# A change to a kernel

A Trainium2 kernel in Tile. Each change is traced through the code before it is run; then its result is given, and at the end why.

## The inputs

From the reference program:

~~~python
D_MODEL = 1024
BATCH = 1
SEQ = 512
DEPTH = 1
DEC_BATCH = 8
DEC_SEQ = 8
PAST_LEN = 1024
PAGE_SIZE = 128
N_HEADS_A = 4
HEAD_DIM_A = 128
WIDTH_A = N_HEADS_A * HEAD_DIM_A
N_HEADS_B = 8
HEAD_DIM_B = 64
WIDTH_B = N_HEADS_B * HEAD_DIM_B
MIX_WIDTH = WIDTH_A + WIDTH_B
CONV_WIDTH = 4
CONV_CH = 3 * WIDTH_A
DELTA_CHUNK = 64
DILATED_PATTERNS = ((128, 1), (512, 4), (2048, 16))
MAX_WINDOW = 2048
Q_BLOCK = 128
D_FF = 4 * D_MODEL
NORM_EPS = 1e-6
SPLIT_SIZES = (3 * WIDTH_A, WIDTH_A, N_HEADS_A, N_HEADS_A, WIDTH_B, WIDTH_B, WIDTH_B)
PROJ_COLS = sum(SPLIT_SIZES)
kernel_name = "hymba_gdn_dilated_swa_step"
_drawn_inputs = setup_inputs
def setup_inputs(seed: int = 0) -> dict:
    key = jax.random.key(seed)
    ks = jax.random.split(key, 20)
    wbuf = min(MAX_WINDOW, PAST_LEN)
    f32 = jnp.float32
    dt = jnp.exp(jax.random.uniform(ks[10], (DEPTH, N_HEADS_A), f32, np.log(1e-3), np.log(1e-1)))
    return {
        "x_prompt": jax.random.normal(ks[0], (BATCH, SEQ, D_MODEL), f32),
        "x_sample": jax.random.normal(ks[1], (DEC_BATCH, DEC_SEQ, D_MODEL), f32),
        "cache_swa_k": jax.random.normal(ks[2], (DEPTH, DEC_BATCH, wbuf, N_HEADS_B, HEAD_DIM_B), f32),
        "cache_swa_v": jax.random.normal(ks[3], (DEPTH, DEC_BATCH, wbuf, N_HEADS_B, HEAD_DIM_B), f32),
        "state_delta": 0.1 * jax.random.normal(ks[4], (DEPTH, DEC_BATCH, N_HEADS_A, HEAD_DIM_A, HEAD_DIM_A), f32),
        "state_conv": jax.random.normal(ks[5], (DEPTH, DEC_BATCH, CONV_WIDTH - 1, CONV_CH), f32),
        "norm1_g": 1.0 + 0.05 * jax.random.normal(ks[6], (DEPTH, D_MODEL), f32),
        "w_in": jax.random.normal(ks[7], (DEPTH, D_MODEL, PROJ_COLS), f32) * D_MODEL ** -0.5,
        "conv_w": jax.random.normal(ks[8], (DEPTH, CONV_WIDTH, CONV_CH), f32) * CONV_WIDTH ** -0.5,
        "a_log": jnp.log(jax.random.uniform(ks[9], (DEPTH, N_HEADS_A), f32, 1.0, 16.0)),
        "dt_bias": dt + jnp.log(-jnp.expm1(-dt)),
        "delta_norm_g": 1.0 + 0.05 * jax.random.normal(ks[11], (DEPTH, HEAD_DIM_A), f32),
        "q_norm_g": 1.0 + 0.05 * jax.random.normal(ks[12], (DEPTH, HEAD_DIM_B), f32),
        "k_norm_g": 1.0 + 0.05 * jax.random.normal(ks[13], (DEPTH, HEAD_DIM_B), f32),
        "w_o": jax.random.normal(ks[14], (DEPTH, MIX_WIDTH, D_MODEL), f32) * MIX_WIDTH ** -0.5,
        "norm2_g": 1.0 + 0.05 * jax.random.normal(ks[15], (DEPTH, D_MODEL), f32),
        "w_up": jax.random.normal(ks[16], (DEPTH, D_MODEL, D_FF), f32) * D_MODEL ** -0.5,
        "w_down": jax.random.normal(ks[17], (DEPTH, D_FF, D_MODEL), f32) * D_FF ** -0.5,
    }
def setup_inputs(seed=0):
    import zlib
    import numpy as np
    out = dict(_drawn_inputs(seed))
    spreads = {}
    factors = {'q_norm_g': 8.0, 'delta_norm_g': 2.756}
    for name, (base, spread) in spreads.items():
        noise = np.random.default_rng([zlib.crc32(name.encode()), seed]).standard_normal(out[name].shape)
        drawn = base * np.exp(spread * noise) if base else spread * noise
        out[name] = __import__('jax').numpy.asarray(drawn.astype(out[name].dtype))
    for name, factor in factors.items():
        out[name] = (out[name] * factor).astype(out[name].dtype)
    return out
~~~

## The kernel

This version passes the check below. Parts that the changes do not touch are left out, as marked.

~~~python
from collections import deque
from contextlib import ExitStack
import numpy as np
import concourse.bass as bass
import concourse.tile as tile
from concourse import mybir
from concourse._compat import with_exitstack
F32 = mybir.dt.float32
F32R = mybir.dt.float32r
AF = mybir.ActivationFunctionType
OP = mybir.AluOpType
AX = mybir.AxisListType
D, SEQ, NB, TS, PAST = 1024, 512, 8, 8, 1024
NT = SEQ + NB * TS
KT = D // 128
HA, DA, HB, DB = 4, 128, 8, 64
CC = 3 * HA * DA
# ... lines 18 to 21 left out
TT = [(0, 128), (128, 128), (256, 128), (384, 128), (512, 64)]
PATTERNS = ((128, 1), (512, 4), (2048, 16))
KROWS = [r for r in range(512) if r % 16 < TS] + list(range(512, PAST))
NK = len(KROWS)
# ... lines 26 to 32 left out
def _consts():
# ... lines 34 to 37 left out
    par, h2, qi = (p // 16) % 2, (p // 8) % 2, p % 8
# ... lines 39 to 41 left out
    for bp in range(4):
# ... lines 43 to 47 left out
    same = (tok[:, None] // 8) == (tok[None, :] // 8)
# ... lines 49 to 67 left out
_OFF, _NC = _offsets()
# ... lines 69 to 72 left out
class Flow:
# ... lines 74 to 80 left out
        self.biases = {None: 0, "fill": 60}
    def add(self, gen, bias=None, fill=False):
        self.tasks.append(Task(gen, self.now, bias, fill))
# ... lines 84 to 88 left out
    def at(self, t):
        c = self.cur
        self.do(lambda: setattr(c, "t", max(c.t, t)))
    def join(self, mark):
        c = self.cur
        self.do(lambda: setattr(c, "t", max(c.t, c.marks[mark])))
    def spawn(self, gen, bias=None):
        self.do(lambda: self.add(gen, bias))
# ... lines 97 to 147 left out
    def run(self):
        while self.tasks:
            best, key = None, None
# ... lines 151 to 157 left out
            for c in self.tasks:
                if c.queue:
                    s = self.start(c)
                    bias = self.biases[c.bias]
                    if best is None or s + bias < key:
                        best, key, at = c, s + bias, s
# ... lines 164 to 169 left out
def hymba_step(ctx: ExitStack, tc: tile.TileContext, a):
    nc = tc.nc
    fl = Flow()
    done = set()
    PSUM = bass.MemoryType.PSUM
    cap, live, pools, home = {}, {}, {}, {}
# ... lines 176 to 179 left out
    def get(use, shape, name, dt=F32):
        k = home[use]
        free = lambda: live[use] < cap[use] and live[k] < cap[k]
        while not free():
            yield free
        live[use] += 1
        live[k] += 1
        return pools[k].tile(shape, dt, name=name, tag=k, bufs=cap[k])
    def rel(*uses):
        def go():
            for u in uses:
                live[u] -= 1
                live[home[u]] -= 1
        fl.do(go)
    def sig(x):
        fl.do(lambda: done.add(x))
# ... lines 196 to 202 left out
    def mm(out, lhsT, rhs, start, stop, share=1):
        n = size(rhs) * (1 if rhs.dtype == F32R else 4)
        cost = max(n / 2.4 + 3, 108) if rhs.dtype == F32R else max(n / 2.4 + 4, 160 if n > 64 else 97)
        cost = cost if share == 1 else cost / share + 15
        fl.op("PE", (cost, n / share * lhsT.shape[0] / 128),
              lambda: nc.tensor.matmul(out, lhsT, rhs, start=start, stop=stop, skip_group_check=True))
    def tr(out, in_, k):
        fl.op("PE", (97, 230), lambda: nc.tensor.transpose(out, in_, ident[:k, :k]))
    def act(out, in_, func=AF.Copy, bias=0.0, scale=1.0, accum=None, mark=None, extra=0):
        cost = (51 if on_psum(in_) else 93) + size(in_) / 1.2 + extra
        cost += (93 if accum is not None else 0) + (93 if ap(bias) or ap(scale) else 0)
        fl.op("ACT", cost, lambda: nc.scalar.activation(out, in_, func, bias=bias, scale=scale,
                                                        accum_out=accum), mark)
# ... lines 216 to 218 left out
    def tt(out, x, y, op, mark=None):
        dve(lambda: nc.vector.tensor_tensor(out, x, y, op=op), out, x, mark=mark)
    def ts(out, x, s1, s2, op0, op1=None):
        k = {} if op1 is None else {"op1": op1}
        dve(lambda: nc.vector.tensor_scalar(out, x, s1, s2, op0=op0, **k), out, x, 61 if ap(s1) else 0, True)
    def stt(out, x, s, y, op0, op1, mark=None):
        dve(lambda: nc.vector.scalar_tensor_tensor(out, x, s, y, op0=op0, op1=op1), out, x,
            61 if ap(s) else 0, mark=mark)
    def cp(out, x, mark=None):
        dve(lambda: nc.vector.tensor_copy(out, x), out, x, 0, True, mark)
    def red(out, x):
        dve(lambda: nc.vector.tensor_reduce(out, x, axis=AX.X, op=OP.add), out, x)
    def recip(out, x):
        dve(lambda: nc.vector.reciprocal(out, x), out, x, size(x) * 7)
    def reduce2(out, x, y, scale, init, op0, op1, acc):
        dve(lambda: nc.vector.tensor_tensor_reduce(out, x, y, scale, init, op0, op1, accum_out=acc), out, x)
    def add_min(out, x, y, m):
        reduce2(out, x, y, -1.0, NEG * -4.0, OP.add, OP.min, m)
    def dot(out, x, y, acc):
        reduce2(out, x, y, 1.0, 0.0, OP.mult, OP.add, acc)
# ... lines 239 to 247 left out
    def dma(dst, src, mark=None):
        fl.op("SP", 4 * size(dst) * dst.shape[0] / 360.0, lambda: nc.sync.dma_start(dst, src), mark)
    go_on = lambda t: None
    f = lambda t: t.bitcast(F32)
    cpool = ctx.enter_context(tc.tile_pool(name="consts", bufs=1))
    bpool = ctx.enter_context(tc.tile_pool(name="big", bufs=6))
    kpool = ctx.enter_context(tc.tile_pool(name="mid", bufs=13))
    upool = ctx.enter_context(tc.tile_pool(name="low", bufs=16))
    ppool = ctx.enter_context(tc.tile_pool(name="ps", bufs=8, space=PSUM))
    dram = ctx.enter_context(tc.tile_pool(name="dr", bufs=1, space=bass.MemoryType.DRAM))
# ... lines 258 to 269 left out
    BIG, MID, ROW = [128, KT, NT], [128, 1040], [128, 612]
    ct = lambda shape, name, dt=F32: cpool.tile(shape, dt, name=name, tag=name, bufs=1)
    ctile = {"cp": ct([128, _NC["cp"]], "cp"), "c": ct([128, _NC["c"]], "c")}
    C = {k: ctile[w][:, o:o + n] for k, (w, o, n) in _OFF.items() if w in ctile}
    ident, ones = C["ident"], C["ones"]
# ... lines 275 to 291 left out
    for kind, c in order:
# ... lines 293 to 345 left out
        dma(ctile["cp"], a["cp"], go_on)
# ... lines 347 to 408 left out
    small = lambda shape, name, n=4: cpool.tile(shape, F32, name=name, tag=name, bufs=n)
    vn = [now("u", [m, 512], f"vn{t}") for t, (o, m) in enumerate(TT)]
    qkT = now("big", [128, 2, 4, NT], "qkT")
# ... lines 412 to 442 left out
    def proj_a():
        for g, n, kk in GROUPS:
            ps = []
            nch = KT // kk
            for i in range(nch):
                wh, wl = yield from take(chunk[g, i])
                for t, (o, m) in enumerate(TT):
                    if i == 0:
                        ps.append((yield from get("pa", [128, 512], "pa")))
                    for j in range(kk):
                        k = i * kk + j
                        if g == "q1":
# ... lines 455 to 457 left out
                            fl.at(xk[w][1])
                        w_h, w_l = wh[:, j * n:(j + 1) * n], wl[:, j * n:(j + 1) * n]
                        if t < 4:
                            x_h, x_l = xh[:, k, o:o + m], xl[:, k, o:o + m]
                            mm(ps[t][:, :n], x_h, w_h, k == 0, False)
                            mm(ps[t][:, :n], x_h, w_l, False, False)
                            mm(ps[t][:, :n], x_l, w_h, False, k == KT - 1)
                        else:
                            mm(ps[t][:, :n], xs2[:, k], w_h, k == 0, False)
                            mm(ps[t][:, :n], xs2[:, k], w_l, False, k == KT - 1)
                        if j % 2:
                            yield 0
                    if i == nch - 1:
                        fl.spawn(take_a(g, t, n, ps[t]))
# ... lines 472 to 474 left out
    def qk_norm(w, t):
        o, m = TT[t]
        x = nat.pop((w, t))
        s = yield from get("sq", [128, 512], "sqn")
        act(s[:m], x[:m], AF.Square)
        ss = small([128, 16], "ss", 10)
# ... lines 481 to 484 left out
        ts(ss[:m, :8], ss[:m, :8], rq1[:m, t:t + 1], EPS, OP.mult, OP.add)
        pow_m_half(ss[:m, 8:], ss[:m, :8], 8)
        yield 0
        ts(ss[:m, 8:], ss[:m, 8:], rs1[:m, t:t + 1], None, OP.mult)
        x3 = x[:m].rearrange("p (h d) -> p h d", d=DB)
        tt(x3, x3, ss[:m, 8:, None].to_broadcast([m, 8, DB]), OP.mult)
        yield 0
        p = yield from get("pt", [128, 4, 128], "qkt")
        for i in range(4):
            tr(p[:, i, :m], x[:m, i * 128:(i + 1) * 128], m)
        rel("nat")
        act(qkT[:, 0 if w == "q" else 1, :, o:o + m], p[:, :, :m], scale=gq8 if w == "q" else C["gk"])
        rel("pt")
        sig((w, t))
    def store_k():
        yield lambda: all(("k", t) in done for t in range(5))
        dma(a["kT"], qkT[:, 1])
# ... lines 502 to 513 stand in the diff
            live["unit"] += 1
            fl.spawn(unit(n), "unit")
            yield 0
    def unit(u):
        p, i = units[u]
        n = (i + 1) * 128
        rows = slice(0, 64), slice(64, 128)
        e = yield from get("ex", MID, "e")
        e = [e[:, h * 512:h * 512 + n] for h in range(2)]
        sm = small([128, 2, 4], "sm", 8)
# ... lines 524 to 526 left out
        for h in range(2):
            ps.append((yield from get("s", [128, 512], "sc")))
        sig(("s", u))
        for h in range(2):
            mm(ps[h][:, :n], qkT[rows[h], 0, p, i * 128:(i + 1) * 128], qkT[rows[h], 1, p, :n], True, True)
        yield 0
        for h in range(2):
            add_min(e[h], ps[h][:, :n], spb["t"][:, 512 - n:], sm[:, h, 0:1])
            rel("s")
            yield 0
        for h in range(2):
            act(e[h], e[h], AF.Exp, sm[:, h, 0:1], -1.0, sm[:, h, 1:2])
        yield 0
        recip(sm[:, :, 2:3], sm[:, :, 1:2])
        eT = yield from get("e", [128, 2, 4, 128], "eT")
        for h in range(2):
            ts(e[h], e[h], sm[:, h, 2:3], None, OP.mult)
# ... lines 544 to 546 left out
            pt = yield from get("pt", [128, 4, 128], "ptp")
            for j in range(i + 1):
                tr(pt[:, j], e[h][:, j * 128:(j + 1) * 128], 128)
            yield 0
            act(eT[:, h, :i + 1], pt[:, :i + 1])
            rel("pt")
# ... lines 553 to 558 left out
        for j in range(i + 1):
            for h in range(2):
                mm(pvs[p][rows[h], i], vn[j][:, (2 * p + h) * 64:(2 * p + h + 1) * 64],
# ... lines 562 to 564 left out
        fl.do(lambda: live.update(unit=live["unit"] - 1, ud=live["ud"] + 1))
        if i == 3:
            yield 0
            mh, ml = mob["t"][:, 0, p, :512], mob["t"][:, 1, p, :512]
            o = pvs.pop(p).rearrange("p a b -> p (a b)")
            act(mh, o)
# ... lines 571 to 596 stand in the diff
                r = slice(h2 * 64, h2 * 64 + 64)
                c = par * 16 + h2 * 8
                for b in range(par, NB, 2):
                    cp(qbd[r, :, b, c:c + 8], qkT[r, 0, :, 512 + b * 8:520 + b * 8], go_on)
# ... lines 601 to 685 stand in the diff
    UW = 604
    def gemm(wh, wl, x_h, x_l, nk, stride, off, after, need=None):
        for hf, (c0, c1) in enumerate(HALF):
            p = yield from get("g", [128, 288], "pg")
            for j in range(nk):
                s = slice(j * stride + off, j * stride + off + 128)
                if need and need(j, hf) not in done:
                    yield lambda: need(j, hf) in done
                mm(p, wh[:, s], x_h[:, j, c0:c1], j == 0, False)
                mm(p, wh[:, s], x_l[:, j, c0:c1], False, False)
                mm(p, wl[:, s], x_h[:, j, c0:c1], False, j == nk - 1)
                yield 0
            fl.spawn(after(hf, p))
    def proj_b():
        yield lambda: "proj_a" in done
        cap["wr"] = 2
        sil["qk"] = yield from get("big", [128, 8, NT], "silqk")
# ... lines 703 to 708 stand in the diff
                fl.spawn(conv(c, u, y), "conv")
                yield from gemm(wh, wl, xh, xl, KT, 128, 0, lambda hf, p: conv_in(c, hf, p, u))
            else:
                fl.spawn(gate(c - 12, y), "conv")
                yield from gemm(wh, wl, xh, xl, KT, 128, 0, lambda hf, p: gate_in(c - 12, hf, p))
# ... lines 714 to 716 left out
    def dest(kind, h):
        if kind < 2:
            return sil["qk"][:, 2 * h + kind]
        return sil["vz"][:, h if kind == 2 else 4 + h]
# ... lines 721 to 723 left out
    def conv_in(c, hf, p, u):
        yield lambda: "rbc" in done
        if hf == 0:
            tt(u[:, 3:291], p, rbc[:, :288], OP.mult)
        else:
            tt(u[:, 291:515], p[:, :224], rbc[:, 288:512], OP.mult)
            tt(smp(u)[:, :, 3:], by8(p[:, 224:]), by8(rbc[:, 512:]), OP.mult)
            sig(("u", c))
        rel("g")
    def conv(c, u, y):
        h, kind = divmod(c, 3)
        ct_ = kind * HA + h
# ... lines 736 to 739 left out
        w = C["cw"][:, ct_ * 4:ct_ * 4 + 4]
        act(y[:, :600], u[:, 0:600], scale=w[:, 0:1])
        for i in range(1, 4):
            yield 0
            stt(y[:, :600], u[:, i:i + 600], w[:, i:i + 1], y[:, :600], OP.mult, OP.add)
# ... lines 745 to 749 left out
        d = dest(kind, h)
        stt(d[:, :512], u[:, :512], 1.0, y[:, :512], OP.add, OP.mult)
        stt(by8(d[:, 512:]), smp(u)[:, :, :8], 1.0, smp(y)[:, :, :8], OP.add, OP.mult)
# ... lines 753 to 783 left out
        act(t0, t0, AF.Exp, scale=-1.0)
# ... lines 785 to 813 left out
    dl = dram.tile([16, 129, 128], F32, name="dl")
    dT = dram.tile([16, 129, 128], F32, name="dT")
    dU = dram.tile([16, 129, 128], F32, name="dU")
    sl = dram.tile([4, 65, 64], F32, name="sl")
    sU = dram.tile([4, 65, 64], F32, name="sU")
    def dap(t, ap_, off=0):
        return bass.AP(tensor=t.tensor, offset=t.offset + off, ap=ap_)
    def zero_fill():
# ... lines 822 to 825 left out
        for t in (dT, dU):
            dma(dap(t, [[2064, 128], [129, 16], [1, 129]]), z[:, None, :].to_broadcast([128, 16, 129]))
            yield 8000
        dma(dap(sU, [[130, 128], [1, 129]]), z)
        dma(dap(sU, [[130, 128], [1, 1]], 129), z[:, 0:1])
        rel("k")
    def gains():
        yield 2600
        ts(gq8, C["gq"], DB ** -0.5, None, OP.mult)
        ts(dgh, C["dg"], 0.5, None, OP.mult)
    chunks = lambda x: x.rearrange("p (c d) -> p c d", d=128)
    kd, L, Vb, Tm, U, AT, S = ([None] * HA for _ in range(7))
    dx = {}
    ssk, ssq, s1, s2n, sv, rk, tq, brk = (ct([128, HA, 5], n) for n in ("ssk", "ssq", "s1", "s2n", "sv", "rk", "tq", "brk"))
    sso, ro = ct([128, 5, HA], "sso"), ct([128, 5, HA], "ro")
    nc.gpsimd.memset(ssk, 1.0)
    nc.gpsimd.memset(ssq, 1.0)
    Es, dlt = [None] * HA, []
    def head_decay(h):
        yield lambda: "decay" in done
        E = yield from get("E", [128, NT], "E")
        p = yield from get("d", [128, 4, 128], "pgr")
        for c in range(4):
            tr(p[:, c], G[:, c, h:h + 1].to_broadcast([128, 128]), 128)
        ps = yield from get("x", [64, 64], "pgs")
        tr(ps, G[:64, 4, h:h + 1].to_broadcast([64, 64]), 64)
        yield 0
        E4, E1 = chunks(E[:, :512]), E[:64, 512:]
        tt(E4, p, G[:, :4, h:h + 1].to_broadcast([128, 4, 128]), OP.subtract)
        ts(E1, ps, G[:64, 4, h:h + 1], None, OP.subtract)
        rel("d", "x")
        yield 0
        for q, sc in ((AF.Abs, 1.0), (AF.Exp, -1.0)):
            act(E4, E4, q, scale=sc)
            act(E1, E1, q, scale=sc)
        Es[h] = E
        sig(("E", h))
    def head_scores(h):
        yield lambda: all(("conv", i, h) in done for i in range(2)) and ("E", h) in done
        qT, kT = sil["qk"][:, 2 * h], sil["qk"][:, 2 * h + 1]
# ... lines 866 to 892 stand in the diff
        tt(s1[:, h], brk[:, h], rk[:, h], OP.mult)
        for c in range(4):
            stt(E4[:, c], kk[:, c], s1[:, h, c:c + 1], E4[:, c], OP.mult, OP.mult)
        stt(E1, sb[:, 0], s1[:64, h, 4:5], E1, OP.mult, OP.mult)
# ... lines 897 to 903 stand in the diff
        pool_tt(at4, at4, C["mu"][:, None, :].to_broadcast([128, 4, 128]), OP.mult)
        pool_tt(AT[h][:64, 512:], AT[h][:64, 512:], C["mus"][:64], OP.mult)
        stt(s2n[:, h], s1[:, h], -1.0, eG[:, :, h], OP.mult, OP.mult)
        ts(sv[:, h], brk[:, h], 0.5, None, OP.mult)
        sig(("at", h))
    def delta_start():
        yield lambda: "proj_b" in done
        cap.update(g=2, d=5)
        fl.biases.update(unit=0)
# ... lines 913 to 919 stand in the diff
            L[h] = chunks(big0[:, 2560 + h * 512:3072 + h * 512])
# ... lines 921 to 933 stand in the diff
        qT, kT, vT = sil["qk"][:, 2 * h], sil["qk"][:, 2 * h + 1], sil["vz"][:, h]
        part = lambda x, c: x[:, c * 128:(c + 1) * 128]
        bc = lambda x: x.to_broadcast([128, 4, 128])
        p = yield from get("d", [128, 4, 128], "pvt")
        for c in range(4):
            tr(p[:, c], part(vT, c), 128)
        pss = yield from get("d", [64, 3, 128], "pss")
        for i, x in enumerate((kT, qT, vT)):
            tr(pss[:, i], x[:, 512:], 128)
        yield 0
        tt(Vb[h][:, :4], p, bc(sv[:, h, :4, None]), OP.mult)
        rel("d")
        sig(("vt", h))
        act(kd[h][:64, 4], pss[:, 0], scale=eGl[:64, 4, h:h + 1])
        act(Vb[h][:64, 4], pss[:, 2], scale=sv[:64, h, 4:5])
        scr = yield from get("t", [128, 128], "scr")
        act(scr[:64], pss[:, 1], AF.Square, accum=ssq[:64, h, 4:5])
# ... lines 951 to 954 left out
        for c in range(4):
            tr(p[:, c], part(kT, c), 128)
        yield 0
        tt(kd[h][:, :4], p, bc(eGl[:, :4, h:h + 1]), OP.mult)
# ... lines 959 to 962 left out
        for c in range(4):
            tr(p[:, c], part(qT, c), 128)
        yield 0
        for c in range(4):
            act(scr, p[:, c], AF.Square, accum=ssq[:, h, c:c + 1])
        rel("d", "t")
        ts(tq[:, h], ssq[:, h], 128 * EPS, 512 * EPS * EPS, OP.mult, OP.add)
        sig(("tq", h))
    def substitution(nb, n, src, buf):
# ... lines 972 to 974 left out
        fl.at(max(dlt))
        dma(lb, src)
        yield 0
        ts(lb, lb, -1.0, None, OP.mult)
        for i in range(1, n):
            tt(pr[:, :i, :i], lb[:, i:i + 1, :i].to_broadcast([nb, i, i]),
# ... lines 981 to 983 left out
        cp(Ut, T.rearrange("p a b -> p b a"))
        return T, Ut
    def sub_sample():
        yield lambda: all(("L", h) in done for h in range(HA))
# ... lines 988 to 990 left out
        T, Ut = yield from substitution(32, 8, dap(sl, blocks), [smp[:32, i * 64:(i + 1) * 64] for i in range(4)])
        dma(dap(sU, blocks), Ut)
        yield 0
        dma(dx["Us"], dap(sU, [[64, 64], [65 * 64, HA], [1, 64]]))
        sig("Us")
    def sub_prompt():
        yield lambda: ("L", 2) in done
# ... lines 998 to 1001 left out
        yield lambda: all(("L", h) in done for h in range(HA))
        blocks = [[16 * 129, 128], [128, 16], [1, 16]]
        T, Ut = yield from substitution(128, 16, dap(dl, blocks), buf)
        yield 0
        dma(dap(dT, blocks), T, "dT")
# ... lines 1007 to 1021 stand in the diff
        for _ in range(2):
            y = yield from get("k", MID, "Y")
            pool_set(y[:, :1024], 0.0)
            fl.do(lambda y=y: YS.append(y))
# ... lines 1026 to 1032 stand in the diff
        fl.at(ut[h])
        flat = lambda x: x.rearrange("p c d -> p (c d)")
        T, Uf, Tf = Tm[h], flat(U[h]), flat(Tm[h])
        for s in (16, 32, 64):
            blk = lambda x, o: x.rearrange("p (n o s) -> p n o s", o=2, s=s)[:, :, o, :]
            py = yield from get("d", [128, 4, 64], "py")
            for c in range(4):
                mm(py[:, c], L[h][:, c], blk(U[h][:, c], 1), True, True)
            yield 0
            ym = C[f"ym{s}"]
            n = 64 // s
            if s < 64:
                y0 = 0 if s == 16 else 512
                Y = chunks(ys[:, y0:y0 + 512])
                tt(blk(ys[:, y0:y0 + 512], 1).rearrange("p (c n) s -> p c n s", c=4),
                   py.rearrange("p c (n s) -> p c n s", s=s),
                   ym.rearrange("p (n s) -> p n s", s=s)[:, None].to_broadcast([128, 4, n, s]), OP.mult)
            else:
                Y = yield from get("t", [128, 4, 64], "Y64")
                tt(Y, py, ym[:, None, :].to_broadcast([128, 4, 64]), OP.mult)
            rel("d")
            yield 0
            pu = yield from get("d", [128, 2, 4, 64], "pu")
            for c in range(4):
                mm(pu[:, 0, c], T[:, c], blk(Y[:, c], 1) if s < 64 else Y[:, c], True, True)
            if s < 64:
                for c in range(4):
                    mm(pu[:, 1, c], Y[:, c], blk(T[:, c], 0), True, True)
            else:
                rel("t")
            yield 0
            for i, x in enumerate((Uf, Tf)[:2 if s < 64 else 1]):
                d = blk(x, 1 - i)
                tt(d, d, pu[:, i].rearrange("p c (n s) -> p (c n) s", s=s), OP.subtract)
            rel("d")
            yield 0
        fl.do(lambda: YS.append(ys))
        sig(("U", h))
# ... lines 1071 to 1075 left out
    def chain(h):
        yield lambda: ("U", h) in done and ("vb", h) in done
        qT, kT = sil["qk"][:, 2 * h], sil["qk"][:, 2 * h + 1]
        qs, vv = (dx["qv"][:, i + h * 128:i + h * 128 + 128] for i in (0, 512))
        for c in range(4):
            o = Vb[h][:, c]
            s = slice(c * 128, (c + 1) * 128)
            p = yield from get("d", [128, 4, 128], "ch")
            if c:
                mm(p[:, 0], kT[:, s], S[h], True, False)
                mm(p[:, 1], qT[:, s], S[h], False, False)
                yield 0
                act(qs, p[:, 1], scale=eG[:, c, h:h + 1], mark="qs")
                stt(o, p[:, 0], s2n[:, h, c:c + 1], o, OP.mult, OP.add)
                yield 0
            mm(p[:, 2], U[h][:, c], o, c == 0, False)
# ... lines 1092 to 1094 left out
            mm(p[:, 3], kd[h][:, c], vv, False, False)
            mm(p[:, 0], AT[h][:, s], vv, True, True)
            yield 0
            if c:
                stt(S[h], S[h], eGL[:, c, h:h + 1], p[:, 3], OP.mult, OP.add)
                tt(o, p[:, 0], qs, OP.add, "o")
            else:
                cp(S[h], p[:, 3])
                cp(o, p[:, 0], "o")
            fl.spawn(chain_end(c, h))
            yield 0
        dma(a["delta_prompt"][h], S[h])
        sig(("chain", h))
    def sample_start():
        yield lambda: "C" in done
        kq = yield from get("k", MID, "kq")
        dx["kq"] = kq[:, :1024].rearrange("p (b c) -> p b c", b=NB)
        pool_set(kq[:, :1024], 0.0)
        sig("ss")
# ... lines 1114 to 1119 stand in the diff
            yield lambda: ("cs", h - 1) in done
# ... lines 1121 to 1135 stand in the diff
        sig(("cs", h))
        o = Vb[h][:64, 4]
        if h:
            yield lambda: ("sn", h - 1) in done
        yield 0
        stt(o, p[:64, 0], s2n[:64, h, 4:5], o, OP.mult, OP.add)
        act(qs, p[64:, 0], mark="qs")
        pool_tt(SO, SO, eGLs[:, :, h:h + 1].to_broadcast([128, NB, 128]), OP.mult, "so")
        yield 0
        mm(p[:64, 2], Us[:, h], o, True, True)
# ... lines 1146 to 1148 left out
        mm(p[:64, 3], AT[h][:64, 512:], vv, True, True)
        yield 0
        stt(o, qs, eG[:64, 4, h:h + 1], p[:64, 3], OP.mult, OP.add)
# ... lines 1152 to 1154 left out
        fl.join("so")
        for i in range(2):
            vbd = yield from get("t", [64, 4, 128], "vbd")
            tt(vbd, vv[:, None, :].to_broadcast([64, 4, 128]),
               C["oh8"][:64, 4 * i:4 * i + 4, None].to_broadcast([64, 4, 128]), OP.mult)
            yield 0
            ps = yield from get("d", [128, 512], "sn")
            mm(ps, kd[h][:64, 4], vbd, True, True)
            rel("t")
            yield 0
            d = SO[:, 4 * i:4 * i + 4]
            tt(d, d, ps.rearrange("p (b v) -> p b v", b=4), OP.add)
            rel("d")
        sig(("sn", h))
        dma(a["delta_sample"][:, h], SO)
        rel("so")
    def head_out(c):
        n = 128 if c < 4 else 64
        yield lambda: all(("o", c, h) in done and ("tq", h) in done for h in range(HA)) and "moa" in dx
        moa = dx["moa"]
        o = dx["VB"][:, c]
        v = small([128, HA], "vo", 5)
        stt(v[:n], sso[:n, c], 1.0 / DA, tq[:n, :, c], OP.mult, OP.add)
# ... lines 1178 to 1180 left out
        tt(m[:n], o[:n], ro[:n, c, :, None].to_broadcast([n, HA, 128]), OP.mult)
        yield 0
        p = yield from get("d", [128, HA, 128], "po")
        for h in range(HA):
            tr(p[:, h, :n], m[:n, h], n)
        yield 0
        cols = slice(c * 128, c * 128 + n)
        stt(m[:, :, :n], p[:, :, :n], dgh, sil["vz"][:, 4:8, cols], OP.mult, OP.mult)
        rel("d")
        act(moa[:, 0, :, cols], m[:, :, :n])
        tt(moa[:, 1, :, cols], m[:, :, :n], f(moa[:, 0, :, cols]), OP.subtract)
        rel("t")
        sig(("out", c))
    def after_front():
        yield lambda: all(("conv", k, h) in done and ("gate", h) in done for k in range(3) for h in range(HA))
        dma(a["conv"], cvo)
# ... lines 1197 to 1203 stand in the diff
        dx["moa"] = yield from get("big", [128, 2, 4, NT], "moa", F32R)
    def after_delta():
        yield lambda: all(("chain", h) in done and ("sn", h) in done for h in range(HA))
        rel("k", "k", "u", "u", "u", "u", "u", "big", "big")
        yield lambda: all(("out", c) in done for c in range(5))
        rel("big")
        cap.update(g=6, wr=4, wh=3, wl=3)
        sig("delta")
    h1, hx, st2, rest = [None] * KT, {}, {}, {}
# ... lines 1213 to 1219 stand in the diff
            h1[m] = x
            sig(("res", m))
            yield 0
    def after_o(m, hf, p, last):
        if ("res", m) not in done:
            yield lambda: ("res", m) in done
        fl.at(rest[m])
        c0, c1 = HALF[hf]
        x = h1[m][:, c0:c1]
        tt(x, p, x, OP.add)
# ... lines 1230 to 1232 left out
        g = C["g2"][:, m:m + 1]
# ... lines 1234 to 1236 left out
        stt(hx["l"][:, m, c0:c1], x, g, f(xh_), OP.mult, OP.subtract)
# ... lines 1238 to 1248 left out
    def proj_o():
        yield lambda: "prompt_attn" in done and "sample_attn" in done
        for kh in (1, 0):
            if kh:
                x = mob["t"]
# ... lines 1254 to 1268 left out
    def stats2():
# ... lines 1270 to 1273 left out
        recip(R2, R2)
# ... lines 1275 to 1278 left out
    def relu2(c, i, hf, p):
# ... lines 1280 to 1283 left out
        stt(r, p, 0.0, st2["R"][:, c0:c1], OP.max, OP.mult)
        stt(q, p, 0.0, r, OP.max, OP.mult)
        rel("g")
        act(hid[c][:, 0, i, c0:c1], q)
        tt(hid[c][:, 1, i, c0:c1], q, f(hid[c][:, 0, i, c0:c1]), OP.subtract)
        rel("rq")
        sig(("hid", c, i, hf))
    def add_down(m, hf, p, last):
        c0, c1 = HALF[hf]
        tt(h1[m][:, c0:c1], p, h1[m][:, c0:c1], OP.add)
        rel("g")
        if last:
            yield 0
            dma(a["yT"][:, m, c0:c1], h1[m][:, c0:c1])
        yield 0
    def mlp_gemm():
        yield lambda: "proj_o" in done
        for kind, c in order:
            if kind == "u":
                hid[c] = yield from get("big", [128, 2, 4, NT], "hid", F32R)
            for i in range(4):
                wh, wl = yield from take(chunk[kind, c, i])
                if kind == "u":
                    need = (lambda j, hf: ("h1", j, hf)) if c == 0 else None
                    yield from gemm(wh, wl, hx["h"], hx["l"], KT, 128, 0, lambda hf, p: relu2(c, i, hf, p), need=need)
                else:
                    if i == 0:
                        yield lambda: all(("hid", c, q, hf) in done for q in range(4) for hf in range(2))
                    for j in range(2):
                        after = lambda hf, p, m=2 * i + j: add_down(m, hf, p, c == 7)
                        yield from gemm(wh, wl, hid[c][:, 0], hid[c][:, 1], 4, 256, j * 128, after)
# ... lines 1315 to 1321 stand in the diff
    fl.add(prep_x())
    fl.add(gains())
    fl.add(proj_a(), "fill", True)
    fl.add(store_k())
    fl.add(sample_attn(), "attn")
# ... lines 1327 to 1333 stand in the diff
        fl.add(head_decay(h))
    fl.add(delta_start())
    fl.add(sub_prompt())
    fl.add(sub_sample())
    for h in range(HA):
        fl.add(head_tokens(h))
    fl.add(ybufs())
    fl.add(sample_start())
    fl.add(sample_end())
    fl.add(prompt_attn())
# ... lines 1344 to 1355 stand in the diff
    fl.run()
def _c(x):
    return np.ascontiguousarray(x)
def _layout(i):
    g = {k: np.asarray(v) for k, v in i.items()}
    x = np.concatenate([g["x_prompt"].reshape(SEQ, D), g["x_sample"].reshape(NB * TS, D)])
    d = {"xT": x.T.reshape(KT, 128, NT).transpose(1, 0, 2)}
    rep = lambda v, n: np.broadcast_to(v.reshape(1, -1), (n, v.size))
    par = {
# ... lines 1365 to 1370 left out
    par.update(_C)
    for w in _NC:
        d[w] = np.concatenate([par[k] for k in _OFF if _OFF[k][0] == w], axis=1)
    w = g["w_in"][0]
    qkva, z, b, a_, qb, kb, vb = np.split(w, np.cumsum([CC, 512, 4, 4, 512, 512]), axis=1)
    qq = np.concatenate([qb, b, a_], axis=1)
# ... lines 1377 to 1389 left out
    ck = g["cache_swa_k"][0][:, KROWS].reshape(NB, 3, 256, 4, 128)
    d["ck"] = ck.transpose(0, 1, 4, 3, 2).reshape(NB, 3, 128, 1024)
    cv = g["cache_swa_v"][0][:, KROWS].reshape(NB, 3, 2, 128, 512)
    d["cv"] = cv.transpose(0, 1, 3, 2, 4).reshape(NB, 3, 128, 1024)
    d["sd"] = g["state_delta"][0].transpose(2, 1, 0, 3).reshape(128, HA, NB * 128)
    d["cvs"] = g["state_conv"][0].reshape(NB, 3, 12, 128).transpose(3, 2, 0, 1).reshape(128, 12, 24)
    return {k: _c(v) for k, v in d.items()}
_OUT = {
    "yT": (128, KT, NT), "kT": (128, 4, NT), "v_prompt": (SEQ, 512), "v_sample": (64, 512),
    "delta_prompt": (HA, 128, 128), "delta_sample": (128, HA, NB, 128),
    "conv": (128, 12, 27),
}
def kernel(**inputs):
# ... lines 1403 to 1408 left out
    for name, v in lay.items():
        arrays[f"in_{name}_dram"] = v
        args[name] = nc.dram_tensor(f"in_{name}_dram", v.shape, mybir.dt.from_np(v.dtype),
                                    kind="ExternalInput").ap()
# ... lines 1413 to 1419 left out
    cv = r["conv"]
# ... lines 1421 to 1431 left out
~~~

## The check

Each version is built for the chip and then run in the instruction-level simulator with its race detector on. The run must end, and the outputs must be finite and agree with the reference within bounds. A version can fail by a data race, a semaphore race, a deadlock, NaN or inf, wrong values, a read of memory that it has not written, or a refusal by the build. The simulator fills memory that was never written with NaN and refuses most reads of bytes that still belong to an earlier tile. Tile gives a tile its slot at its first write; tiles of one tag take their slots in the order in which the code first writes them, while other ready work may be reordered; a deadlock over slots is found when the kernel is built.

## Change 1, to the kernel above

~~~diff
--- before.py
+++ after.py
@@ -502,12 +502,11 @@
     units = [(p, i) for p in range(4) for i in range(4)]
     mob, pvs, spb = {}, {}, {}
     live["unit"] = live["ud"] = 0
-    NU, NS = 3, 16
+    NU, NS, NP = 3, 16, 5
     def prompt_attn():
         yield lambda: all((w, t) in done for w in "qkv" for t in range(4))
         mob["t"] = yield from get("big", [128, 2, 4, NT], "mob", F32R)
-        spb["S"] = yield from get("k", MID, "spb")
-        spb["t"] = spb["S"][:, 512:1024]
+        spb["t"] = yield from get("k", [128, 512], "spb")
         dma(spb["t"], a["cf"])
         for n in range(len(units)):
             yield lambda: live["unit"] < NU
@@ -571,26 +570,110 @@
             tt(ml, o, f(mh), OP.subtract)
             rel("pv")
             sig(("attn", p))
-    kvq = []
+    kvq = {}
     def kv_loader():
-        for q in range(48):
-            bp, r = divmod(q, 12)
-            kind, r = divmod(r, 6)
-            par, pc = divmod(r, 3)
-            x = yield from get("kv", MID, "kv")
-            x = x[:, :1024]
-            dma(x, a["cv" if kind else "ck"][2 * bp + par, pc], lambda t, x=x: kvq.append((x, t)))
-            yield 0
+        for kind, bp in (("k", 0), ("k", 1), ("v", 0), ("k", 2), ("v", 1), ("k", 3), ("v", 2), ("v", 3)):
+            for par in range(2):
+                for pc in range(3):
+                    x = yield from get("kv", MID, "kv")
+                    x = x[:, :1024]
+                    key = kind, bp, par, pc
+                    dma(x, a["c" + kind][2 * bp + par, pc], lambda t, x=x, key=key: kvq.update({key: (x, t)}))
+                    yield 0
         sig("kv")
+    def sample_unit(bp, qbd, sbt, sbn, msel):
+        mh, ml = mob["t"][:, 0], mob["t"][:, 1]
+        def piece(kind, par, pc, n):
+            yield lambda: (kind, bp, par, pc) in kvq
+            x, t = kvq.pop((kind, bp, par, pc))
+            fl.at(t)
+            return x.rearrange("p (a k) -> p a k", a=n)
+        s1 = yield from get("sp", [128, 512], "s1")
+        s2 = yield from get("sp", [128, 320], "s2")
+        for par in range(2):
+            for pc in range(3):
+                x = yield from piece("k", par, pc, 4)
+                for p in range(4):
+                    r = slice(p * 32, p * 32 + 32)
+                    dst = s1[r, pc * 256:pc * 256 + 256] if pc < 2 else s2[r, :256]
+                    mm(dst, qbd[:, p, 2 * bp + par], x[:, p], par == 0 and pc in (0, 2), False, 4)
+                    rel("kv")
+                yield 0
+            for p in range(4):
+                mm(s2[p * 32:p * 32 + 32, 256:320], qbd[:, p, 2 * bp + par], qkT[:, 1, p, 512:], False, False, 4)
+        sig(("sa", bp))
+        e = yield from get("es", [128, 832], "es")
+        sm = small([128, 12], "sms")
+        cp(sbt[:, NK:], sbn[:, bp * 64:bp * 64 + 64])
+        add_min(e[:, :512], s1, sbt[:, :512], sm[:, 0:1])
+        add_min(e[:, 512:], s2, sbt[:, 512:], sm[:, 1:2])
+        rel("sp", "sp")
+        tt(sm[:, 2:3], sm[:, 0:1], sm[:, 1:2], OP.min)
+        yield 0
+        act(e, e, AF.Exp, sm[:, 2:3], -1.0, sm[:, 3:4])
+        yield 0
+        recip(sm[:, 4:5], sm[:, 3:4])
+        ts(sm[:, 5:9], msel, sm[:, 4:5], None, OP.mult)
+        x = yield from get("es", [128, 7, 128], "eTs")
+        p1 = yield from get("sp", [128, 4, 128], "pts1")
+        for j in range(4):
+            tr(p1[:, j], e[:, j * 128:(j + 1) * 128], 128)
+        yield 0
+        act(x[:, :4], p1)
+        rel("sp")
+        p2 = yield from get("sp", [128, 3, 128], "pts2")
+        for j in range(2):
+            tr(p2[:, j], e[:, 512 + j * 128:640 + j * 128], 128)
+        tr(p2[:64, 2], e[:, NK:], 128)
+        rel("es")
+        yield 0
+        cp(x[:, 4:6], p2[:, :2])
+        cp(x[:64, 6], p2[:64, 2])
+        rel("sp")
+        if bp:
+            yield lambda: ("sv", bp - 1) in done
+        o = yield from get("sp", [128, 2, 128], "os")
+        for par in range(2):
+            for pc in range(3):
+                v = yield from piece("v", par, pc, 2)
+                for j in range(2):
+                    for p in range(4):
+                        mm(o[p * 32:p * 32 + 32, par], x[:, 2 * pc + j, p * 32:p * 32 + 32],
+                           v[:, j, p * 128:(p + 1) * 128], par == 0 and pc == 0 and j == 0, False, 4)
+                    rel("kv")
+                yield 0
+            for p in range(4):
+                mm(o[p * 32:p * 32 + 32, par], x[:64, 6, p * 32:p * 32 + 32],
+                   vn[4][:64, p * 128:(p + 1) * 128], False, False, 4)
+        rel("es")
+        sig(("sv", bp))
+        oc = small([128, 64], "oc", 2)
+        ts(oc, o[:, 0, :64], sm[:, 5:6], None, OP.mult)
+        for q in range(1, 4):
+            stt(oc, o[:, q // 2, (q % 2) * 64:(q % 2) * 64 + 64], sm[:, 5 + q:6 + q], oc, OP.mult, OP.add)
+        rel("sp")
+        yield 0
+        pt = yield from get("sp", [128, 128], "ocT")
+        tr(pt[:64], oc, 128)
+        v = pt[:64].rearrange("d (p a h q) -> d p a h q", p=4, a=2, h=2)
+        for h2 in range(2):
+            r = slice(h2 * 64, h2 * 64 + 64)
+            c = slice(512 + bp * 16, 528 + bp * 16)
+            dh = mh[r, :, c].rearrange("d p (a q) -> d p a q", a=2)
+            dl = ml[r, :, c].rearrange("d p (a q) -> d p a q", a=2)
+            act(dh, v[:, :, :, h2])
+            tt(dl, v[:, :, :, h2], f(dh), OP.subtract)
+        rel("sp")
+        sig(("so", bp))
     def sample_attn():
-        yield lambda: live["ud"] >= NS and all((w, 4) in done for w in "qkv")
+        yield lambda: live["ud"] >= NS and ("pb", NP) in done and all((w, 4) in done for w in "qkv")
         cs = yield from get("k", MID, "cs")
         dma(cs[:, :_NC["cs"]], a["cs"], "cs")
         sb, sbn, msel = (cs[:, _OFF[k][1]:_OFF[k][1] + _OFF[k][2]] for k in ("sb", "sbn", "msel"))
         sbt = cs[:, _OFF["sb"][1]:_OFF["sb"][1] + NK + 64]
         qbd = yield from get("k", [128, 4, NB, 32], "qbd")
         pool_set(qbd, 0.0)
-        fl.spawn(kv_loader())
+        fl.spawn(kv_loader(), "kv")
         yield 0
         for par in range(2):
             for h2 in range(2):
@@ -601,85 +684,11 @@
                 yield 0
         yield 200
         fl.join("cs")
-        mh, ml = mob["t"][:, 0], mob["t"][:, 1]
-        used = 0
-        def piece(a_):
-            yield lambda: len(kvq) > used
-            fl.at(kvq[used][1])
-            return kvq[used][0].rearrange("p (a k) -> p a k", a=a_)
         for bp in range(4):
-            s1 = yield from get("sp", [128, 512], "s1")
-            s2 = yield from get("sp", [128, 320], "s2")
-            for par in range(2):
-                for pc in range(3):
-                    x = yield from piece(4)
-                    for p in range(4):
-                        r = slice(p * 32, p * 32 + 32)
-                        dst = s1[r, pc * 256:pc * 256 + 256] if pc < 2 else s2[r, :256]
-                        mm(dst, qbd[:, p, 2 * bp + par], x[:, p], par == 0 and pc in (0, 2), False, 4)
-                    used += 1
-                    rel("kv")
-                    yield 0
-                for p in range(4):
-                    mm(s2[p * 32:p * 32 + 32, 256:320], qbd[:, p, 2 * bp + par], qkT[:, 1, p, 512:], False, False, 4)
-            e = yield from get("es", [128, 832], "es")
-            sm = small([128, 12], "sms")
-            cp(sbt[:, NK:], sbn[:, bp * 64:bp * 64 + 64])
-            add_min(e[:, :512], s1, sbt[:, :512], sm[:, 0:1])
-            add_min(e[:, 512:], s2, sbt[:, 512:], sm[:, 1:2])
-            rel("sp", "sp")
-            tt(sm[:, 2:3], sm[:, 0:1], sm[:, 1:2], OP.min)
-            yield 0
-            act(e, e, AF.Exp, sm[:, 2:3], -1.0, sm[:, 3:4])
-            yield 0
-            recip(sm[:, 4:5], sm[:, 3:4])
-            ts(sm[:, 5:9], msel, sm[:, 4:5], None, OP.mult)
-            x = yield from get("es", [128, 7, 128], "eTs")
-            p1 = yield from get("sp", [128, 4, 128], "pts1")
-            for j in range(4):
-                tr(p1[:, j], e[:, j * 128:(j + 1) * 128], 128)
-            p2 = yield from get("sp", [128, 3, 128], "pts2")
-            for j in range(2):
-                tr(p2[:, j], e[:, 512 + j * 128:640 + j * 128], 128)
-            tr(p2[:64, 2], e[:, NK:], 128)
-            rel("es")
-            yield 0
-            act(x[:, :4], p1)
-            cp(x[:, 4:6], p2[:, :2])
-            cp(x[:64, 6], p2[:64, 2])
-            rel("sp", "sp")
-            o = yield from get("sp", [128, 2, 128], "os")
-            for par in range(2):
-                for pc in range(3):
-                    v = yield from piece(2)
-                    for j in range(2):
-                        for p in range(4):
-                            mm(o[p * 32:p * 32 + 32, par], x[:, 2 * pc + j, p * 32:p * 32 + 32],
-                               v[:, j, p * 128:(p + 1) * 128], par == 0 and pc == 0 and j == 0, False, 4)
-                    used += 1
-                    rel("kv")
-                    yield 0
-                for p in range(4):
-                    mm(o[p * 32:p * 32 + 32, par], x[:64, 6, p * 32:p * 32 + 32],
-                       vn[4][:64, p * 128:(p + 1) * 128], False, False, 4)
-            rel("es")
-            oc = small([128, 64], "oc", 2)
-            ts(oc, o[:, 0, :64], sm[:, 5:6], None, OP.mult)
-            for q in range(1, 4):
-                stt(oc, o[:, q // 2, (q % 2) * 64:(q % 2) * 64 + 64], sm[:, 5 + q:6 + q], oc, OP.mult, OP.add)
-            rel("sp")
-            yield 0
-            pt = yield from get("sp", [128, 128], "ocT")
-            tr(pt[:64], oc, 128)
-            v = pt[:64].rearrange("d (p a h q) -> d p a h q", p=4, a=2, h=2)
-            for h2 in range(2):
-                r = slice(h2 * 64, h2 * 64 + 64)
-                c = slice(512 + bp * 16, 528 + bp * 16)
-                dh = mh[r, :, c].rearrange("d p (a q) -> d p a q", a=2)
-                dl = ml[r, :, c].rearrange("d p (a q) -> d p a q", a=2)
-                act(dh, v[:, :, :, h2])
-                tt(dl, v[:, :, :, h2], f(dh), OP.subtract)
-            rel("sp")
+            if bp:
+                yield lambda: ("sa", bp - 1) in done
+            fl.spawn(sample_unit(bp, qbd, sbt, sbn, msel), "attn")
+        yield lambda: all(("so", bp) in done for bp in range(4))
         rel("k", "k", "u")
         sig("sample_attn")
     sil = {}
@@ -703,6 +712,7 @@
         sil["vz"] = yield from get("big", [128, 8, NT], "silvz")
         for c in range(16):
             wh, wl = yield from take(chunk["b", c])
+            sig(("pb", c))
             y = yield from get("cv", ROW, "y")
             if c < 12:
                 u = yield from get("cv", ROW, "u")
@@ -866,27 +876,30 @@
         part = lambda x, c: x[:, c * 128:(c + 1) * 128]
         E4, E1 = chunks(Es[h][:, :512]), Es[h][:64, 512:]
         AT[h] = yield from get("u", [128, NT], "at")
-        scr = yield from get("t", [128, 4, 128], "scr")
+        sb = yield from get("d", [64, 2, 64], "sb")
+        p = yield from get("d", [128, 4, 128], "kp")
+        mm(sb[:, 0], kT[:, 512:], kT[:, 512:], True, True)
+        mm(sb[:, 1], kT[:, 512:], qT[:, 512:], True, True)
+        for c in range(4):
+            mm(p[:, c], part(kT, c), part(qT, c), True, True)
+        scr = AT[h][:64, 512:]
+        yield 0
+        dot(scr, sb[:, 0], ident[:64, :64], ssk[:64, h, 4:5])
+        at4 = chunks(AT[h][:, :512])
+        tt(at4, p, E4, OP.mult)
+        tt(scr, sb[:, 1], E1, OP.mult)
+        rel("d")
         kk = yield from get("d", [128, 4, 128], "kk")
-        sb = yield from get("d", [64, 2, 64], "sb")
         for c in range(4):
             mm(kk[:, c], part(kT, c), part(kT, c), True, True)
-        mm(sb[:, 0], kT[:, 512:], kT[:, 512:], True, True)
-        mm(sb[:, 1], kT[:, 512:], qT[:, 512:], True, True)
-        kp = yield from get("d", [128, 4, 128], "kp")
-        for c in range(4):
-            mm(kp[:, c], part(kT, c), part(qT, c), True, True)
+        scr = yield from get("t", [128, 4, 128], "scr")
         yield 0
         for c in range(4):
             dot(scr[:, c], kk[:, c], ident, ssk[:, h, c:c + 1])
-        dot(scr[:64, 0, :64], sb[:, 0], ident[:64, :64], ssk[:64, h, 4:5])
         rel("t")
         ts(ssk[:, h], ssk[:, h], 4 * EPS, None, OP.add)
         yield 0
         pow_m_half(rk[:, h], ssk[:, h], 5, "rk")
-        at4 = chunks(AT[h][:, :512])
-        tt(at4, kp, E4, OP.mult)
-        tt(AT[h][:64, 512:], sb[:, 1], E1, OP.mult)
         yield 0
         fl.join("rk")
         tt(brk[:, h], bet[:, :, h], rk[:, h], OP.mult)
@@ -897,7 +910,7 @@
         yield 0
         dma(dap(dl, [[128, 128], [129 * 128, 4], [1, 128]], h * 4 * 129 * 128), E4, "dl")
         dma(dap(sl, [[64, 64], [1, 64]], h * 65 * 64), E1, go_on)
-        rel("d", "d", "d", "E")
+        rel("d", "d", "E")
         fl.do(lambda c=fl.cur: dlt.append(c.marks["dl"]))
         sig(("L", h))
         yield 0
@@ -913,7 +926,7 @@
         big0 = yield from get("big", [128, 4608], "big0")
         big1 = yield from get("big", [128, 4608], "big1")
         dx["VB"] = big1[:, :2560].rearrange("p (c h d) -> p c h d", c=5, h=HA)
-        yield lambda: "S" in spb
+        St = yield from get("k", [128, 512], "S")
         dx["qv"] = yield from get("k", MID, "qv")
         for h in range(HA):
             kd[h] = chunks(big0[:, h * 640:(h + 1) * 640])
@@ -921,13 +934,8 @@
             Vb[h] = dx["VB"][:, :, h]
             Tm[h] = chunks(big1[:, 2560 + h * 512:3072 + h * 512])
             U[h] = chunks(sil["vz"][:, h, :512])
-            S[h] = spb["S"][:, h * 128:(h + 1) * 128]
+            S[h] = St[:, h * 128:(h + 1) * 128]
         sig("C")
-        for h in range(HA):
-            yield lambda: ("L", h) in done
-            dma(L[h], dap(dl, [[128, 128], [129 * 128, 4], [1, 128]], h * 4 * 129 * 128), "Lr")
-        fl.join("Lr")
-        sig("Lr")
     def head_tokens(h):
         yield lambda: "C" in done and ("at", h) in done and ("conv", 2, h) in done
         yield lambda: h == 0 or ("vt", h - 1) in done
@@ -1007,15 +1015,18 @@
         dma(dap(dU, blocks), Ut, "dT")
         rel("u", "u")
         yield lambda: "C" in done
-        for h in range(HA):
-            full = [[128, 128], [129 * 128, 4], [1, 128]]
+        full = [[128, 128], [129 * 128, 4], [1, 128]]
+        for hs in ((0, 1), (2, 3)):
+            for h in hs:
+                dma(L[h], dap(dl, full, h * 4 * 129 * 128), go_on)
             fl.join("dT")
-            dma(Tm[h], dap(dT, full, h * 4 * 129 * 128), go_on)
-        for h in range(HA):
-            if ("vt", h) not in done:
-                yield lambda: ("vt", h) in done
-            dma(U[h], dap(dU, full, h * 4 * 129 * 128), lambda t, h=h: ut.update({h: t}))
-            fl.spawn(levels(h), "levels")
+            for h in hs:
+                dma(Tm[h], dap(dT, full, h * 4 * 129 * 128), go_on)
+            for h in hs:
+                if ("vt", h) not in done:
+                    yield lambda: ("vt", h) in done
+                dma(U[h], dap(dU, full, h * 4 * 129 * 128), lambda t, h=h: ut.update({h: t}))
+                fl.spawn(levels(h), "levels")
     YS, ut = [], {}
     def ybufs():
         yield lambda: "C" in done
@@ -1026,7 +1037,7 @@
         yield lambda: all(("U", h) in done for h in range(HA))
         rel("k", "k")
     def levels(h):
-        yield lambda: "Lr" in done and YS
+        yield lambda: YS and h in ut
         while not YS:
             yield lambda: YS
         ys = YS.pop()
@@ -1114,6 +1125,14 @@
     def sample_end():
         yield lambda: ("cs", HA - 1) in done
         rel("k")
+    sos = {}
+    def load_state():
+        yield lambda: "C" in done
+        for h in range(HA):
+            x = yield from get("so", MID, "so")
+            x = x[:, :1024]
+            dma(x, a["sd"][:, h], lambda t: sos.update({h: (x.rearrange("p (b v) -> p b v", b=NB), t)}))
+            yield 0
     def chain_sample(h):
         yield lambda: "ss" in done and "Us" in done and ("vs", h) in done
         if h:
@@ -1121,15 +1140,13 @@
         qT, kT = sil["qk"][:, 2 * h, 512:], sil["qk"][:, 2 * h + 1, 512:]
         kq, Us = dx["kq"], dx["Us"]
         qs, vv = dx["smp"][:, :128], dx["smp"][:, 128:256]
-        SO = yield from get("so", MID, "so")
-        SO = SO[:, :1024]
-        dma(SO, a["sd"][:, h], "so")
-        SO = SO.rearrange("p (b v) -> p b v", b=NB)
+        yield lambda: h in sos
+        SO, at = sos[h]
         for x, o in ((kT, 0), (qT, 64)):
             d = bass.AP(tensor=kq.tensor, offset=kq.offset + o, ap=[kq.ap[0], [136, NB], [1, TS]])
             cp(d, by8(x))
         yield 0
-        fl.join("so")
+        fl.at(at)
         p = yield from get("d", [128, 4, 128], "cs")
         for b in range(NB):
             mm(p[:, 0], kq[:, b], SO[:, b], b == 0, b == NB - 1)
@@ -1197,7 +1214,7 @@
         rel("u", "u")
     def after_attn():
         yield lambda: all(("attn", p) in done for p in range(4))
-        rel("u", "u", "u", "u")
+        rel("u", "u", "u", "u", "k")
         sig("prompt_attn")
         yield lambda: "sample_attn" in done
         rel("big")
@@ -1213,7 +1230,7 @@
     R2 = ct([128, 5], "R2")
     nc.gpsimd.memset(R2, 1.0)
     def load_res():
-        yield lambda: "prompt_attn" in done
+        yield lambda: "kv" in done
         for m in range(KT):
             x = yield from get("h1", [128, NT], "h1")
             dma(x, a["xT"][:, m], lambda t, m=m: rest.update({m: t}))
@@ -1315,7 +1332,7 @@
                 rel("wh", "wl")
             if kind == "d":
                 rel("big")
-    fl.biases.update(unit=0, conv=0, cs=0, levels=0, attn=0)
+    fl.biases.update(kv=3000, unit=0, conv=0, cs=0, levels=0, attn=0)
     fl.add(load_x())
     fl.add(loader())
     fl.add(splitter())
@@ -1327,7 +1344,7 @@
     fl.add(decay())
     fl.add(zero_fill())
     fl.add(proj_b(), "fill", True)
-    fl.add(after_front())
+    fl.add(after_front(), "kv")
     for h in range(HA):
         fl.add(head_scores(h))
     for h in range(HA):
@@ -1344,12 +1361,13 @@
     fl.add(after_attn())
     for h in range(HA):
         fl.add(chain(h))
+    fl.add(load_state(), "kv")
     for h in range(HA):
         fl.add(chain_sample(h), "cs")
     for c in (4, 0, 1, 2, 3):
         fl.add(head_out(c))
     fl.add(after_delta())
-    fl.add(load_res())
+    fl.add(load_res(), "kv")
     fl.add(proj_o(), "fill", True)
     fl.add(stats2())
     fl.add(mlp_gemm(), "fill", True)
~~~

### Trace

**Step 1, the hunks in order.**
- `NP = 5` is added. `spb["t"]` becomes its own `[128, 512]` tile of use "k".
- `kvq` becomes a dict. `kv_loader` loads k0, k1, v0, k2, v1, k3, v2, v3, six pieces each. The body of the `bp` loop becomes `sample_unit`, with signals "sa", "sv" and "so". PSUM use "sp" is now shared by overlapping units.
- `sample_attn` also waits for `("pb", 5)`, and `proj_b` signs it.
- `head_scores` is reordered from three "d" banks to two. Its small scratch is now `AT[h][:64, 512:]`.
- `delta_start` takes `St` from "k". The loads of `L` move to `sub_prompt`, in pairs, and `levels` waits for `h in ut`.
- `load_state` prefetches the "so" tiles.
- `after_attn` releases one more "k". `load_res` waits for "kv". Biases of 3000 are added.

**Step 2, spb and S.** Before, one "k" tile served both uses and was released in `after_delta`. Now `spb["t"]` is taken in `prompt_attn` and released by the extra "k" in `after_attn`, after all `("attn", p)`. `St` and `qv` are the two that `rel("k", "k", ...)` in `after_delta` frees. The counts balance. Is `S[h]` written before it is read? At c = 0, `cp(S[h], p[:, 3])` writes it, and `if c:` guards the earlier reads. This closes.

**Step 3, head_scores.** `sb` and `p` hold two banks. `dot(scr, sb[:, 0], ident...)` writes the 64 columns of `AT[h]`, then `tt(scr, sb[:, 1], E1, OP.mult)` overwrites them. The accumulator reaches `ssk[:64, h, 4:5]`. `tt(at4, p, E4, ...)` reads `E4` before the later `stt` overwrites it. One `rel("d")` pays for `p`; `kk` is then taken, and the final `rel("d", "d", "E")` pays for `sb` and `kk`. `scr` is rebound to a "t" tile before the four `kk` dots. Each DVE operation has at most one PSUM tensor input. Ordering is by tracked tile accesses. This holds.

**Step 4, L, Tm, U.** `sub_prompt` passes `all(("L", h) in done ...)` and "C" before `dma(L[h], ...)`. The store into `dl` is issued before `sig(("L", h))`. For hs = (0, 1), the L loads come first, then Tm, then U with `ut.update({h: t})`, then `levels(h)`. The last pair is the same. `levels` reads `L[h]` only once `h in ut`, after the L load was issued, and the load's completion is a tracked dependency. `U[h]` lies over `sil["vz"][:, h, :512]`; `("vt", h)` still gates its load. No missing writer.

**Step 5, load_state.** The callback `lambda t: sos.update({h: (x.rearrange(...), t)})` binds `h` and `x` late, unlike `kv_loader`, which binds `x=x, key=key`. Could it see h + 1? `yield 0` follows each `dma`, and `if c.queue:` shows that a task's queued work is picked separately. If the queue drains before the generator resumes, the callback sees its own h. The lines that advance a task are left out, so no fault is shown. A released "so" tile is replaced only after the store to `a["delta_sample"][:, h]` was issued.

**Step 6, PSUM groups in sample_unit.** For `s1`, start is set at par 0, pc 0, for each of four quadrants. For `s2` it is set at par 0, pc 2. The PSUM page makes a start clear a bank in the written quadrant only. pc 1 writes columns 256 to 511 of `s1` with bits clear and overwrites; par = 1 accumulates onto both parities' masked queries. `s2[..., 256:320]` comes after the pc 2 start and overwrites first. `o` starts at par 0, pc 0, j 0, and par 1 columns are clear. Sound.

**Step 7, sbt shared between units.** `cp(sbt[:, NK:], sbn[...])` for unit 1 might precede unit 0's `add_min`. Unit 1 is spawned after `("sa", 0)`, but must first get `s1` and `s2` and run its six K pieces. Whichever is issued first, a mixed order would give wrong bias columns. Unit 0's `cp` and both `add_min` follow its `sig` with only a possible wait on "es". With es free they are issued at once. Unit 0 releases its two "sp" only after them; the cap of "sp" is left out. Unit 1 also needs about six loads first. Not shown to fail.

**Step 8, the kv releases.** `kv_loader` takes one tile per piece, 48 in all. In the K part, `rel("kv")` stands at the indentation of `mm(dst, ...)`, inside `for p in range(4)`. So piece (k, 0, 0, 0) is released four times, the first after the p = 0 matmul, while p = 1, 2, 3 still read `x`. K: 24 pieces × 4 = 96. In the V part it stands inside `for j in range(2)`: 24 × 2 = 48. Total 144 releases against 48 gets, a surplus of 96. The old code released once per piece, beside `used += 1`.

`rel` lowers both `live[u]` and `live[home[u]]`, so the test in `get` no longer bounds "kv", nor the total of its home tag. After k0 the counters are already 18 too low. Stale data does not follow: Tile frees a slot only after all accessors of the old tile.

**Step 9, can the surplus end in a cycle?** Tiles of one tag get slots in first-write order. `es` tiles have 832 or 896 columns, wider than `ROW`, so their home is likely the MID tag too. If k1 and v0 (12 tiles), with `cs` and `qbd`, are first written before unit 0's `eTs`, then 14 tiles want 13 slots; v0 waits for `eTs`, and `eTs` waits for a slot. Against that, one piece costs 4·1024·128/360 = 1456 ns in the flow's estimate, while its four K matmuls cost about 490 ns. The loader is the slower side and carries bias 3000, so it may not run ahead. Other users of that tag lose their total bound permanently as well. The `home` and `cap` tables are left out.

**Step 10, sp order.** Unit 2 could hold `s1` and `s2` waiting for k2, which is loaded after v0, while unit 0 waits for `o`. With two "sp" this would stop if v0 fills kv; the surplus removes that kv bound in the flow.

**Step 11, forecast.** The data paths close. The one certain defect is the surplus of 96 releases. It disables slot accounting, and the way it would show first is a slot deadlock at build. Emission follows estimated time, so survival remains quite possible. The forecast is a deadlock, at low confidence.

Verdict before the run: it deadlocks (chance of passing: 43 in 100).

### Result

The version deadlocked.

~~~text
DeadlockException: Deadlock detected!
Tile es_2180 (needed by I-2192, InstCustomDveAnt from kernel.py::234) is waiting for a slot of tag 'K' of pool 'mid' (bufs=13); all of that tag's slots are held by cs_1960, kv_2151, kv_2159, kv_2165, kv_2171, kv_2178, qbd_1961, wh_1974, wh_2087, wl_1975, wl_2088, wr_2006, wr_2097.
If the tiles on a line above must be live at the same time, raise bufs= for their tag or give some of them another tag.
  line 1433, in kernel: with _tile.TileContext(nc) as tc:
~~~

## Trying a fix

Step 8 found it: 144 `rel("kv")` against 48 gets leave `live` of the home tag too low. So `get` let es_2180, first written by `add_min` (line 234), be placed while five kv, cs, qbd and six weight tiles held all 13 slots of K. Each piece needs one release.

~~~diff
--- before.py
+++ after.py
@@ -598,5 +598,5 @@
                     dst = s1[r, pc * 256:pc * 256 + 256] if pc < 2 else s2[r, :256]
                     mm(dst, qbd[:, p, 2 * bp + par], x[:, p], par == 0 and pc in (0, 2), False, 4)
-                    rel("kv")
+                rel("kv")
                 yield 0
             for p in range(4):
@@ -641,5 +641,5 @@
                         mm(o[p * 32:p * 32 + 32, par], x[:, 2 * pc + j, p * 32:p * 32 + 32],
                            v[:, j, p * 128:(p + 1) * 128], par == 0 and pc == 0 and j == 0, False, 4)
-                    rel("kv")
+                rel("kv")
                 yield 0
             for p in range(4):
~~~

Each of the 48 pieces is now released once, after its last matmul is emitted, so `get` bounds the use and its home tag again. The restored bound could expose a wait in the flow: a later unit may hold "sp" banks while an earlier one waits for V pieces behind them in the loader. The caps are left out, but the staggered order of loads, K ahead of V by one unit, looks made for true counts. A pass is likely. Chance of passing: 82 in 100.

The patched version passed the check.

The pass confirms that the surplus releases made the deadlock, and the feared wait over "sp" did not come. The patch cures the fault for the check and gives up only the early releases; the change stays whole. The two hunks ran together, so neither is proven alone. "be placed" is wrong: `es_2180` was handed out but still waiting for a slot. The patched version was not run on a chip.

## Why change 1 failed

The rule comes from `get` and `rel` in the kernel: `get` admits a tile while `live` is below `cap` for the use and for its home tag, so the counts bound the live tiles only if each get is paid back by at most one release, after the last use. Before the change, `rel("kv")` stood beside `used += 1`, outside the loops over `p` and `j`, once per piece.

On a chip. The build stops while the instructions are being ordered, so no program exists and nothing reaches a chip.

The trace in hindsight. The trace forecast a deadlock, at low confidence, and the run bore it out. Step 8 decided it, and its counts recount correctly.

Step 9 has the kind of wait right and its details wrong: "v0 waits for `eTs`, and `eTs` waits for a slot". In the message the tile without a slot is `es_2180`, the name given to `e`. Its sum of 12 kv tiles with `cs` and `qbd` is not what the message lists either: five kv and six weight tiles stand beside those two.

Step 9 guessed the home of "es" from widths, with `home` and `cap` left out; the message confirms that it shares tag 'K' with kv. The late binding of step 5, the `sbt` order of step 7 and the "sp" order of step 10 also stand in the patched version, so they did not fail the check there.

To carry over. When a loop body moves into a new function and a per-piece release loses its companion line, here `used += 1`, recount releases against gets at the new indentation. In this kernel a surplus release lets `get` hand out more tiles than the tag has slots.
